# A change to a kernel

A Trainium2 kernel in raw Bass. Each change is traced through the code before it is run; then its result is given, and at the end why.

## The inputs

From the reference program:

~~~python
D_MODEL = 2048
BATCH = 1
SEQ = 256
DEPTH = 1
CTX_LEN = 256
GRID_W = 64
MLA_HEADS = 8
QK_NOPE_DIM = 128
QK_ROPE_DIM = 64
V_HEAD_DIM = 128
Q_LORA_RANK = 512
KV_LORA_RANK = 256
MLA_WIDTH = MLA_HEADS * V_HEAD_DIM
ATTN_SCALE = (QK_NOPE_DIM + QK_ROPE_DIM) ** -0.5
ROPE_BASE = 10000.0
Q_BLOCK = 128
CONV_WIDTH = D_MODEL - MLA_WIDTH
CONV_K = 3
Q_END = Q_LORA_RANK
KV_END = Q_END + KV_LORA_RANK
KR_END = KV_END + QK_ROPE_DIM
IN_COLS = KR_END + 3 * CONV_WIDTH
N_EXPERTS = 32
N_EXPERT_GROUPS = 4
TOPK_GROUPS = 2
TOP_K = 4
EXPERT_FF = 256
SHARED_FF = 512
ROUTED_SCALE = 2.5
N_MOD = 6
NORM_EPS = 1e-6
kernel_name = "hybrid_mla_shortconv_moe_dit_block"
_drawn_inputs = setup_inputs
def setup_inputs(seed: int = 0) -> dict:
    key = jax.random.key(seed)
    ks = jax.random.split(key, 26)
    f32 = jnp.float32
    def nrm(k, shape, s):
        return jax.random.normal(k, shape, f32) * s
    def gain(k, shape):
        return 1.0 + 0.02 * jax.random.normal(k, shape, f32)
    d = D_MODEL
    return {
        "x": nrm(ks[0], (BATCH, SEQ, d), 1.0),
        "c": nrm(ks[1], (BATCH, d), 1.0),
        "ctx": nrm(ks[2], (BATCH, CTX_LEN, d), 1.0),
        "c_ctx": nrm(ks[3], (d,), 1.0),
        "w_mod": nrm(ks[4], (DEPTH, d, N_MOD * d), 0.5 * d ** -0.5),
        "b_mod": nrm(ks[5], (DEPTH, N_MOD * d), 0.02),
        "attn_norm": gain(ks[6], (DEPTH, d)),
        "w_in": nrm(ks[7], (DEPTH, d, IN_COLS), d ** -0.5),
        "q_a_norm": gain(ks[8], (DEPTH, Q_LORA_RANK)),
        "w_q_b": nrm(ks[9], (DEPTH, Q_LORA_RANK, MLA_HEADS * (QK_NOPE_DIM + QK_ROPE_DIM)), Q_LORA_RANK ** -0.5),
        "kv_a_norm": gain(ks[10], (DEPTH, KV_LORA_RANK)),
        "w_kv_b": nrm(ks[11], (DEPTH, KV_LORA_RANK, MLA_HEADS * (QK_NOPE_DIM + V_HEAD_DIM)), KV_LORA_RANK ** -0.5),
        "conv_w": nrm(ks[12], (DEPTH, CONV_K, CONV_WIDTH), CONV_K ** -0.5),
        "o_norm_mla": gain(ks[13], (DEPTH, MLA_WIDTH)),
        "o_norm_conv": gain(ks[14], (DEPTH, CONV_WIDTH)),
        "w_out": nrm(ks[15], (DEPTH, d, d), d ** -0.5),
        "ffn_norm": gain(ks[16], (DEPTH, d)),
        "w_router": nrm(ks[17], (DEPTH, d, N_EXPERTS), d ** -0.5),
        "router_bias": nrm(ks[18], (DEPTH, N_EXPERTS), 0.01),
        "w_exp_gate": nrm(ks[19], (DEPTH, N_EXPERTS, d, EXPERT_FF), d ** -0.5),
        "w_exp_up": nrm(ks[20], (DEPTH, N_EXPERTS, d, EXPERT_FF), d ** -0.5),
        "w_exp_down": nrm(ks[21], (DEPTH, N_EXPERTS, EXPERT_FF, d), EXPERT_FF ** -0.5),
        "w_sh_gate": nrm(ks[22], (DEPTH, d, SHARED_FF), d ** -0.5),
        "w_sh_up": nrm(ks[23], (DEPTH, d, SHARED_FF), d ** -0.5),
        "w_sh_down": nrm(ks[24], (DEPTH, SHARED_FF, d), SHARED_FF ** -0.5),
        "final_norm": gain(ks[25], (d,)),
    }
def setup_inputs(seed=0):
    import zlib
    import numpy as np
    out = dict(_drawn_inputs(seed))
    spreads = {}
    factors = {'attn_norm': 3.251,
     'q_a_norm': 7.341,
     'o_norm_mla': 3.425,
     'o_norm_conv': 3.056,
     'final_norm': 2.717}
    for name, (base, spread) in spreads.items():
        noise = np.random.default_rng([zlib.crc32(name.encode()), seed]).standard_normal(out[name].shape)
        drawn = base * np.exp(spread * noise) if base else spread * noise
        out[name] = __import__('jax').numpy.asarray(drawn.astype(out[name].dtype))
    for name, factor in factors.items():
        out[name] = (out[name] * factor).astype(out[name].dtype)
    return out
~~~

## The kernel

This version passes the check below. Parts that the changes do not touch are left out, as marked.

~~~python
from contextlib import ExitStack
import numpy as np
import concourse.bass as bass
from concourse import mybir
from concourse.alu_op_type import AluOpType as ALU
ACT = mybir.ActivationFunctionType
AX = mybir.AxisListType
F32 = mybir.dt.float32
BF16 = mybir.dt.bfloat16
I32 = mybir.dt.int32
P = 128
D = 2048
T = 256
KC = D // P
HEADS, NOPE, ROPE, VD = 8, 128, 64, 128
QL, KVL = 512, 256
CW = D - HEADS * VD
KR0 = QL + KVL
CONV0 = KR0 + ROPE
NE, NG, FF = 32, 4, 256
EPS = 1e-6
SCALE = float(NOPE + ROPE) ** -0.5
GRID_W = 64
ROUTED_SCALE = 2.5
TOP_K = 4
SLOTS = 64
PASSES = T // SLOTS
BIG = 1e30
C_ID, C_ONE, C_ROTQ, C_DUP, C_ROTK = 0, 128, 256, 384, 512
C_COS, C_SIN, C_SEL2, C_SUM4, C_TRI, C_IOTA, C_LOW, C_HALF = 640, 896, 1152, 1160, 1192, 1320, 1384, 1400
NCONST = 1401
V_AN, V_QN, V_KN, V_CW, V_OM, V_OC, V_FN = 0, 16, 20, 22, 46, 54, 62
NVEC = 78
# ... lines 34 to 61 left out
def block_kernel(nc, x, c, ctx_in, c_ctx, w_mod, b_mod, attn_norm, w_in, q_a_norm, w_q_b, kv_a_norm, w_kv_b,
                 conv_w, o_norm_mla, o_norm_conv, w_out, ffn_norm, w_router, router_bias,
                 w_exp_gate, w_exp_up, w_exp_down, w_sh_gate, w_sh_up, w_sh_down, final_norm, consts, out):
    with ExitStack() as stack:
        def sb(name, shape, dt=F32):
            return stack.enter_context(nc.sbuf_tensor(name, shape, dt))
        def sem(name):
            return stack.enter_context(nc.semaphore(name))
# ... lines 70 to 77 left out
        modT = sb("modT", [P, 96, 2])
# ... lines 79 to 90 left out
        amul2 = sb("amul2", [P, KC])
# ... lines 92 to 102 left out
        more = sb("more", [P, NE // 2], I32)
# ... lines 104 to 115 left out
        down = [slot[4 + u].rearrange("p (k n) -> p k n", k=2) for u in range(2)]
# ... lines 117 to 143 left out
        xg = nreg[:, 0:2048].rearrange("p (c s) -> p c s", c=KC)
# ... lines 145 to 150 left out
        before, iota = cst[:, C_TRI:C_TRI + P], cst[:, C_IOTA:C_IOTA + SLOTS]
        low = cst[:, C_LOW:C_LOW + NG * NG].rearrange("p (a b) -> p a b", a=NG)
        ps = stack.enter_context(nc.psum_tensor("ps", [P, 8, 512], F32))
# ... lines 154 to 181 left out
                                                  sem("hT_dve"))
        split_act, split_ready = sem("split_act"), sem("split_ready")
        rt_rows, rt_copied, rt_full, rt_sig, mask_ready, rank_full, rank_ready = (
            sem("rt_rows"), sem("rt_copied"), sem("rt_full"), sem("rt_sig"), sem("mask_ready"), sem("rank_full"),
            sem("rank_ready"))
        sh_gate, sh_up, sh_silu, sh_act, sh_down = (sem("sh_gate"), sem("sh_up"), sem("sh_silu"), sem("sh_act"),
                                                          sem("sh_down"))
        gu_in = [sem(f"gu_in{q}") for q in range(4)]
        gu_used = [sem(f"gu_used{q}") for q in range(4)]
        down_in, down_used = sem("down_in"), [sem(f"down_used{u}") for u in range(2)]
        pick_ready, pickw_ready, gx_full, gx_act, gx_dve, pickT_full, pickT_out = (
            sem("pick_ready"), sem("pickw_ready"), sem("gx_full"), sem("gx_act"), sem("gx_dve"), sem("pickT_full"),
            sem("pickT_out"))
        gu_full, silu_done, act_ready, actT_full, actT_out, dn_full, ye_out, sc_full, y_add = (
            sem("gu_full"), sem("silu_done"), sem("act_ready"), sem("actT_full"), sem("actT_out"), sem("dn_full"),
            sem("ye_out"), sem("sc_full"), sem("y_add"))
        mean_sq, root, mean_wide, root_wide = sem("mean_sq"), sem("root"), sem("mean_wide"), sem("root_wide")
        fin_h, fin_sq, fin_done, stored = sem("fin_h"), sem("fin_sq"), sem("fin_done"), sem("stored")
        v_step = sem("v_step")
# ... lines 201 to 206 left out
        wu = w_exp_up[0].rearrange("e (c p) n -> p e c n", p=P)
        wd = w_exp_down[0].rearrange("e (c p) n -> p e c n", p=P)
        sg = w_sh_gate[0].rearrange("(c p) n -> p c n", p=P)
        su = w_sh_up[0].rearrange("(c p) n -> p c n", p=P)
        sd = w_sh_down[0].rearrange("(c p) n -> p c n", p=P)
        def k_of(s, k):
            return slot[s].rearrange("p (k n) -> p k n", k=k)
        FIRST = 0
        MOD_SLOTS = [0, 1, 2, 5]
        W_OUT = [(n, half) for n in range(4) for half in (1, 0)]
        USES = 10
        WO_USE = [(j % 3, USES + j // 3 + 1) for j in range(len(W_OUT))]
        SH_USE = [14, 14, 13, 1, 1, 5]
        block = stack.enter_context(nc.Block())
        @block.sync
        def _(sp):
# ... lines 223 to 231 left out
            def load_mod(g, u):
                for half in range(2):
                    s = MOD_SLOTS[2 * u + half]
                    sp.dma_start(k_of(s, 8), wm[:, 8 * half:8 * half + 8, bass.ds(g * 512, 512)])\
                      .then_inc(w_full[s], 16)
# ... lines 237 to 250 left out
            def load_group(i, u):
                for q in range(4):
                    if q == 3:
                        sp.wait_ge(mod_rows, 4 * i + u + 8)
                    elif not (i is FIRST and u == 0):
                        sp.wait_ge(m_used[q], 4 * i + u)
                    sp.dma_start(mslot[q], wm[:, 4 * q:4 * q + 4, bass.ds((4 * i + u + 8) * 512, 512)])\
                      .then_inc(m_full[q], 16)
            def load_conv(i, s, col):
                sp.dma_start(k_of(s, KC), wi[:, :, bass.ds(col + i * 256, 256)]).then_inc(w_full[s], 16)
            sp.wait_ge(q_full, 2)
            load_conv(0, 0, CONV0 + CW)
# ... lines 263 to 289 left out
            sp.dma_start(wr[:, :, :], w_router[0].rearrange("(c p) n -> p c n", p=P)).then_inc(router_in, 16)
            sp.dma_start(rb[:, :], router_bias.to_broadcast([P, NE])).then_inc(router_in, 16)
            for j, ((n, half), (s, use)) in enumerate(zip(W_OUT, WO_USE)):
                if j < 3:
# ... lines 294 to 308 left out
            sp.wait_ge(split_ready, 2)
            sp.dma_start(k_of(3, KC), su[:, :, FF:2 * FF]).then_inc(w_full[3], 16)
            def load_quarter(i, q):
                for u in range(2):
                    for g, src in ((0, wg), (1, wu)):
                        sp.dma_start(gu[:, q, u, g, :, :].rearrange("p k n -> p (k n)").rearrange("p (k n) -> p k n", k=4),
                                     src[:, bass.ds(2 * i + u, 1), 4 * q:4 * q + 4, :]
                                     .rearrange("p a c n -> p (a c) n")).then_inc(gu_in[q], 16)
            def load_down(i):
                for u in range(2):
                    if i is not FIRST:
                        sp.wait_ge(down_used[u], i)
                    sp.dma_start(down[u], wd[:, bass.ds(2 * i + u, 1), :, :].rearrange("p a c n -> p (a c) n"))\
                      .then_inc(down_in, 16)
            sp.wait_ge(sh_gate, 2)
            load_quarter(0, 0)
            sp.wait_ge(sh_up, 2)
            load_quarter(0, 1)
            sp.wait_ge(sh_gate, 4)
            load_quarter(0, 2)
            sp.wait_ge(sh_up, 4)
            load_quarter(0, 3)
            sp.wait_ge(sh_down, 16)
            load_down(FIRST)
            with sp.Fori(1, NE // 2) as i:
                for q in range(4):
                    sp.wait_ge(gu_used[q], i)
                    load_quarter(i, q)
                load_down(i)
            sp.wait_ge(gu_used[0], NE // 2)
            sp.dma_start(gainB, final_norm.rearrange("(a d) -> a d", a=1).to_broadcast([P, D])).then_inc(gain_in, 16)
            for t in range(2):
# ... lines 341 to 344 left out
        def _(pool):
            nc.gpsimd.memset(csT[:, :, :], 0.0).then_inc(zeroed, 1)
            nc.gpsimd.memset(upad[:, :, :], 0.0).then_inc(zeroed, 1)
            roots = [0]
            def power(v):
                roots[0] += 1
                pool.wait_ge(mean_sq, roots[0])
                nc.gpsimd.tensor_tensor(v, v, cst[:, C_HALF:C_HALF + 1].to_broadcast(list(v.shape)), ALU.pow)\
                    .then_inc(root, 1)
            power(tiny[:, 8:12])
            pool.wait_ge(mods_ready, 1)
            for m in range(8):
                if m >= 2:
                    pool.wait_ge(diag_used, m - 1)
                for j in range(4):
                    at = (2 if m < 4 else 5) * KC + 4 * (m % 4) + j
                    ins = nc.gpsimd.tensor_scalar(diag[:, m % 2, 128 * j:128 * j + 128], ident, modT[:, at, 0:1],
                                                  None, ALU.mult)
                ins.then_inc(diag_ready, 1)
            for at in (10, 11, 14, 15):
                power(stat[:, at:at + 1])
        @block.tensor
        def _(pe):
            def mm(o, l, r, start, stop):
                return nc.tensor.matmul(o, l, r, start=start, stop=stop)
# ... lines 370 to 374 left out
            def mod_cols_of(n, b):
                pe.wait_ge(part_full, n + 1)
                if n is not FIRST:
                    pe.wait_ge(modT_done, n)
                for j in range(4):
                    ins = mm(ps[:, 5, 8 * b + 2 * j:8 * b + 2 * j + 2], part[:, b, 128 * j:128 * j + 128], sel2,
                             True, True)
                ins.then_inc(mod_cols, 1)
            def first_groups(i, first):
                for u in range(2):
                    if not first:
# ... lines 386 to 440 left out
            mm(ps[:, 2, :], cst[:, C_DUP:C_DUP + P], krs[:, :], True, True)
            mm(ps[:, 3, 0:T], cst[:, C_ROTK:C_ROTK + P], krs[:, 0:T], True, True).then_inc(kr_mm, 1)
            pe.wait_ge(mean_wide, 2)
            pe.wait_ge(kr_done, 1)
            pe.wait_ge(kv_out, 2)
            def conv_blocks(i, s, first_bank):
                pe.wait_ge(w_full[s], 16 * i + 16 * 6)
                w = k_of(s, KC)
                for m in range(2):
                    for k in range(KC):
                        ins = mm(ps[:, first_bank + m, 0:T], w[:, k, 128 * m:128 * m + 128], nT[:, k, 0:T],
                                 k == 0, k == KC - 1)
                    ins.then_inc(conv_full, 1)
            def group_rows(i, u):
                for k in range(KC):
                    q = k // 4
                    if k % 4 == 0:
                        pe.wait_ge(m_full[q], 16 * (4 * i + u) + 16)
                    ins = mm(ps[32 * (k % 4):32 * (k % 4) + 32, 6 + u % 2, :], csT[:, k, :], mslot[q][:, k % 4, :],
                             k < 4, k >= 12)
                    if k % 4 == 3:
                        ins.then_inc(m_used[q] if q < 3 else mod_rows, 1)
# ... lines 463 to 479 left out
            def project(j, width, steps):
                if j >= 4:
                    pe.wait_ge(proj_dve if j % 2 else proj_act, (j - 4) // 2 + 1)
                for n, (ls, r) in enumerate(steps):
                    for u, l in enumerate(ls):
                        rows_ = slice(P // len(ls) * u, P // len(ls) * (u + 1))
                        ins = mm(ps[rows_, j % 4, 0:width], l, r, n == 0, n == len(steps) - 1)
                ins.then_inc(proj_full, 1)
            def rotate(p):
                pe.wait_ge(proj_act, 3 * (p // 2) + p % 2 + 1)
                if p >= 2:
                    pe.wait_ge(qr_ready, p - 1)
                mm(ps[:, 6 + p % 2, 0:T], cst[:, C_ROTQ:C_ROTQ + P], qraw[:, p % 2, :], True, True).then_inc(rot_full, 1)
            pe.wait_ge(q_ready, 1)
            for s in range(2):
# ... lines 495 to 517 left out
            for m in range(8):
                pe.wait_ge(diag_ready, m + 1)
                if m >= 2:
                    pe.wait_ge(gate_done, m - 1)
                mm(ps[:, 6 + m % 2, :], ones, diag[:, m % 2, :], True, True).then_inc(diag_used, 1)
            pe.wait_ge(proj_act, 14)
            pe.wait_ge(proj_dve, 14)
            def scores(n):
                h, t = n // 2, n % 2
                r = 64 * (h % 2)
                if n >= 2:
                    pe.wait_ge(exp_done, n - 1)
                mm(ps[:, n % 2, :], qnT[:, h, 128 * t:128 * t + 128], knT[:, h, :], True, False)
                mm(ps[:, n % 2, :], qrT[r:r + 64, h // 2, 128 * t:128 * t + 128], krT[r:r + 64, :], False, True)\
                    .then_inc(score_full, 1)
            def head_square(h):
                if h == 0:
                    pe.wait_ge(gate_done, 8)
                pe.wait_ge(msq, h + 1)
                mm(ps[:, 7, 0:T], ones, sqr[:, h % 4, :], h == 0, h == 7).then_inc(msq_used, 1)
# ... lines 538 to 594 left out
            for t in range(2):
                ins = mm(ps[:, 5, 32 * t:32 * t + 32], part[:, 0, 128 * t:128 * t + 128], sum4, True, True)
            ins.then_inc(rt_full, 1)
            for u in range(2):
# ... lines 599 to 608 left out
                if u == 0:
                    pe.wait_ge(mask_ready, 1)
                    mm(ps[:, 5, 0:32], before, mask[:, 0, :], True, True)
                    mm(ps[:, 5, 32:64], ones, mask[:, 0, :], True, False)
                    mm(ps[:, 5, 32:64], before, mask[:, 1, :], False, True)
                    mm(ps[:, 5, 64:96], ones, mask[:, 0, :], True, False)
                    mm(ps[:, 5, 64:96], ones, mask[:, 1, :], False, True).then_inc(rank_full, 1)
                    pe.wait_ge(rank_ready, 1)
                w = k_of(4 + u, 2)
                pe.wait_ge(w_full[4 + u], 16 * SH_USE[4 + u])
                pe.wait_ge(sh_act, 2 * u + 2)
                for j in range(8):
                    t, m = j // 4, j % 4
                    if 8 * u + j >= 4:
                        pe.wait_ge(y_add, 8 * u + j - 3)
                    for k in range(2):
                        ins = mm(ps[:, 4 + m, :], shT[:, k, 128 * t:128 * t + 128], w[:, k, 512 * m:512 * m + 512],
                                 k == 0, k == 1)
                    ins.then_inc(sh_down, 1)
            def pair_pass(i, t, last):
                pe.wait_ge(pick_ready, t + 1)
                for b in range(4):
                    if b >= 2:
                        pe.wait_ge((gx_act, gx_dve)[b % 2], 2 * t + 1)
                    for j in range(4):
                        k = 4 * b + j
                        for n in range(6):
                            ins = mm(ps[:, b % 2, 128 * j:128 * j + 128], parts[n % 3][:, n // 3, 128 * k:128 * k + 128],
                                     pick[:, n // 3, :], n == 0, n == 5)
                    ins.then_inc(gx_full, 1)
                pe.wait_ge(pickw_ready, t + 1)
                for j in range(2):
                    ins = nc.tensor.transpose(ps[:, 3, 128 * j:128 * j + 128], pickw[:, j, :], ident)
                ins.then_inc(pickT_full, 1)
                for q in range(4):
                    pe.wait_ge(gu_in[q], 64 * i + 64)
                    pe.wait_ge((gx_act, gx_dve)[q % 2], 2 * t + (q // 2 + 1))
                    for k in range(4):
                        for u in range(2):
                            ins = mm(ps[64 * u:64 * u + 64, 2, :], xg[:, 4 * q + k, 64 * u:64 * u + 64],
                                     gu[:, q, u, :, k, :], q == 0 and k == 0, q == 3 and k == 3)
                    if q == 3:
                        ins.then_inc(gu_full, 1)
                    elif last:
                        ins.then_inc(gu_used[q], 1)
                pe.wait_ge(act_ready, t + 1)
                for k in range(2):
                    ins = nc.tensor.transpose(ps[:, 3, 256 + 128 * k:384 + 128 * k], act[:, 1, 128 * k:128 * k + 128], ident)
                    if k == 0 and last:
                        ins.then_inc(gu_used[3], 1)
                ins.then_inc(actT_full, 1)
                pe.wait_ge(down_in, 32 * i + 32)
                pe.wait_ge(actT_out, t + 1)
                def scatter(n):
                    pe.wait_ge(ye_out, 4 * t + (n + 1))
                    for h in range(2):
                        m = 2 * n + h
                        pe.wait_ge(y_add, 8 * t + (16 + max(m - 1, 0)))
                        ins = mm(ps[:, 6 + h, :], pickT[:, 128 * h:128 * h + 128], ye[:, 512 * n:512 * n + 512], True, True)
                        if n == 2 and h == 0 and last:
                            ins.then_inc(down_used[1], 1)
                    ins.then_inc(sc_full, 1)
                for n in range(4):
                    if n >= 2:
                        pe.wait_ge(ye_out, 4 * t + (n - 1))
                    for k in range(2):
                        for u in range(2):
                            ins = mm(ps[64 * u:64 * u + 64, 4 + n % 2, :], actT[:, k, 64 * u:64 * u + 64],
                                     down[u][:, k, 512 * n:512 * n + 512], k == 0, k == 1)
                            if n == 3 and k == 1 and u == 0 and last:
                                ins.then_inc(down_used[0], 1)
                    ins.then_inc(dn_full, 1)
                    if n == 0:
                        pe.wait_ge(pickT_out, t + 1)
                    else:
                        scatter(n - 1)
                scatter(3)
            passes = pe.alloc_register("pe_passes")
            pe.reg_mov(passes, 0)
            pe.wait_ge(rank_ready, 1)
            pe.wait_ge(y_add, 16)
            with pe.Fori(0, NE // 2) as i:
                extra = pe.value_load(more[0:1, bass.ds(i, 1)], min_val=0, max_val=PASSES - 1)
                with pe.If(extra > 0):
                    with pe.Fori(1, extra + 1):
                        pair_pass(i, pe.snap(passes, min_val=0, max_val=64), False)
                        pe.reg_add(passes, passes, 1)
                pair_pass(i, pe.snap(passes, min_val=0, max_val=64), True)
                pe.reg_add(passes, passes, 1)
        @block.scalar
        def _(sc):
            def copy(o, i_):
                return nc.scalar.activation(o, i_, ACT.Copy)
            sc.wait_ge(small_in, 16 * 11)
            nc.scalar.activation(csil[:, :], crow[:, :], ACT.Silu).then_inc(silu_c, 1)
            sc.wait_ge(x_in, 16)
            for t in range(2):
                nc.scalar.activation(nreg[:, 2048 * t:2048 * t + 2048], xres[:, t, :], ACT.Square,
                                     accum_out=stat[:, t:t + 1]).then_inc(squares, 1)
            sc.wait_ge(ctx_ld, 16)
            for t in range(2):
                nc.scalar.activation(nreg[:, 2048 * t + 4096:2048 * t + 6144], ctxs[:, t, :], ACT.Square,
                                     accum_out=stat[:, t + 2:t + 3]).then_inc(squares, 1)
            def rows_out(n, bank, b, first):
                sc.wait_ge(mod_rows, n + 1)
                if not first:
                    sc.wait_ge(mod_cols, n - 1)
                copy(part[:, b, :], ps[:, bank, :]).then_inc(part_full, 1)
            rows_out(0, 6, 0, True)
            rows_out(1, 7, 1, True)
            with sc.Fori(1, 4) as i:
                rows_out(2 * i, 6, 0, False)
                rows_out(2 * i + 1, 7, 1, False)
            sc.wait_ge(amul_ready, 1)
            for k in range(KC):
                sc.wait_ge(xT_full, k + 1)
                nc.scalar.activation(nT[:, k, T:2 * T], ps[:, 2 * (k % 2) + 1, 0:T], ACT.Identity, bias=modT[:, k, 1:2],
                                     scale=amul[:, k, 1:2]).then_inc(nT_ctx, 1)
            for m in range(4):
                sc.wait_ge(q_full, m + 1)
# ... lines 729 to 735 left out
            def square_root(v):
                wide[0] += 1
                sc.wait_ge(mean_wide, wide[0])
                nc.scalar.activation(v, v, ACT.Sqrt).then_inc(root_wide, 1)
# ... lines 740 to 771 left out
            def exponentials(n):
                sc.wait_ge(neg_max, n + 1)
                if n >= 2:
                    sc.wait_ge(pT_full, n - 1)
                nc.scalar.activation(prob[:, n % 2, :], ps[:, n % 2, :], ACT.Exp, bias=stat[:, 4 + n % 2:5 + n % 2],
                                     scale=SCALE, accum_out=stat[:, 6 + n % 2:7 + n % 2]).then_inc(exp_done, 1)
            def head_square(h):
                sc.wait_ge(o_out, h + 1)
                if h >= 4:
                    sc.wait_ge(msq_used, h - 3)
                nc.scalar.activation(sqr[:, h % 4, :], oT[:, h, :], ACT.Square).then_inc(msq, 1)
            sc.wait_ge(csq_used, 8)
            exponentials(0)
            for n in range(2 * HEADS):
# ... lines 786 to 791 left out
                copy(pT[:, h % 2, :, 128 * (n % 2):128 * (n % 2) + 128],
                     ps[:, 2 + n % 2, :].rearrange("p (k q) -> p k q", k=4)).then_inc(pT_out, 1)
                if n % 2 and h:
                    head_square(h - 1)
            head_square(HEADS - 1)
# ... lines 797 to 801 left out
            for b in range(0, 8, 2):
                sc.wait_ge(hT_full, b + 1)
                for k in (2 * b, 2 * b + 1):
                    ins = nc.scalar.activation(hT[:, k, :], ps[:, b % 4, T * (k % 2):T * (k % 2) + T], ACT.Identity,
                                               bias=modT[:, 3 * KC + k, 0:1], scale=amul2[:, k:k + 1])
                ins.then_inc(hT_act, 1)
            sc.wait_ge(hT_full, 8)
# ... lines 809 to 811 left out
            nc.scalar.activation(sig[:, :, :], ps[:, 5, 0:64].rearrange("p (t e) -> p t e", t=2), ACT.Sigmoid)\
                .then_inc(rt_sig, 1)
            for t in range(2):
                copy(parts[0][:, t, :], xh[:, t, :]).then_inc(split_act, 1)
            for n in range(4):
                sc.wait_ge(sh_gate, n + 1)
                if n >= 2:
                    sc.wait_ge(sh_act, n - 1)
                nc.scalar.activation(shS[:, n % 2, :], ps[:, n % 2, 0:T], ACT.Silu).then_inc(sh_silu, 1)
            def pair_pass(t):
                for b in (0, 2):
                    sc.wait_ge(gx_full, 4 * t + (b + 1))
                    for j in range(4):
                        k = 4 * b + j
                        ins = nc.scalar.activation(xg[:, k, :], ps[:, b % 2, 128 * j:128 * j + 128], ACT.Identity,
                                                   bias=modT[:, 3 * KC + k, 0:1], scale=amul2[:, k:k + 1])
                    ins.then_inc(gx_act, 1)
                sc.wait_ge(pickT_full, t + 1)
                copy(pickT[:, :], ps[:, 3, 0:256]).then_inc(pickT_out, 1)
                sc.wait_ge(gu_full, t + 1)
                nc.scalar.activation(act[:, 0, :], ps[:, 2, 0:FF], ACT.Silu).then_inc(silu_done, 1)
                sc.wait_ge(actT_full, t + 1)
                copy(actT[:, :, :].rearrange("p k s -> p (k s)"), ps[:, 3, 256:512]).then_inc(actT_out, 1)
                for n in range(4):
                    sc.wait_ge(dn_full, 4 * t + (n + 1))
                    copy(ye[:, 512 * n:512 * n + 512], ps[:, 4 + n % 2, :]).then_inc(ye_out, 1)
            passes = sc.alloc_register("act_passes")
            sc.reg_mov(passes, 0)
            sc.wait_ge(rank_ready, 1)
            with sc.Fori(0, NE // 2) as i:
                extra = sc.value_load(more[0:1, bass.ds(i, 1)], min_val=0, max_val=PASSES - 1)
                with sc.If(extra > 0):
                    with sc.Fori(1, extra + 1):
                        pair_pass(sc.snap(passes, min_val=0, max_val=64))
                        sc.reg_add(passes, passes, 1)
                pair_pass(sc.snap(passes, min_val=0, max_val=64))
                sc.reg_add(passes, passes, 1)
            for t in range(2):
                sc.wait_ge(fin_h, t + 1)
                nc.scalar.activation(hT.rearrange("p c t -> p (c t)")[:, 2048 * t:2048 * t + 2048], xres[:, t, :],
                                     ACT.Square, accum_out=stat[:, 12 + t:13 + t]).then_inc(fin_sq, 1)
        @block.vector
        def _(ve):
            V = nc.vector
            steps = [0]
            def link(ins):
                steps[0] += 1
                ins.then_inc(v_step, 1)
                ve.wait_ge(v_step, steps[0])
            roots = [0]
            wide = [0]
            def rsqrt_wide(o, i_, n):
                V.tensor_scalar(o, i_, 1.0 / n, EPS, ALU.mult, ALU.add).then_inc(mean_wide, 1)
                wide[0] += 1
                ve.wait_ge(root_wide, wide[0])
                link(V.reciprocal(o, o))
            def rsqrt(o, i_, n):
                V.tensor_scalar(o, i_, 1.0 / n, EPS, ALU.mult, ALU.add).then_inc(mean_sq, 1)
                roots[0] += 1
                ve.wait_ge(root, roots[0])
# ... lines 872 to 880 left out
            for t in range(2):
                V.tensor_scalar(xs[:, t, :], xres[:, t, :], tiny[:, 8 + t:9 + t], None, ALU.mult).then_inc(xs_ready, 1)
            for t in range(2):
                V.tensor_scalar(ctxs[:, t, :], ctxs[:, t, :], tiny[:, 10 + t:11 + t], None, ALU.mult).then_inc(xs_ready, 1)
            def cols_out(n, b):
                ve.wait_ge(mod_cols, n + 1)
                V.tensor_copy(modT[:, bass.ds(4 * n, 4), :], ps[:, 5, 8 * b:8 * b + 8].rearrange("p (c v) -> p c v", v=2))\
                    .then_inc(modT_done, 1)
# ... lines 889 to 894 left out
            V.scalar_tensor_tensor(out=amul[:, :, :], in0=modT[:, 16:32, :], scalar=1.0,
                                   in1=vecT[:, V_AN:V_AN + KC].unsqueeze(2).to_broadcast([P, KC, 2]),
                                   op0=ALU.add, op1=ALU.mult).then_inc(amul_ready, 1)
            ve.wait_ge(amul_ready, 1)
            for k in range(KC):
# ... lines 900 to 917 left out
            link(V.tensor_tensor(krs[:, 0:T], ps[:, 3, 0:T], sinT, ALU.mult))
            V.tensor_tensor(krT[:, 0:T], krT[:, 0:T], krs[:, 0:T], ALU.add).then_inc(kr_done, 1)
            ve.wait_ge(q_out, 4)
            ve.wait_ge(kv_out, 2)
# ... lines 922 to 929 left out
                def tap(j, m):
                    return vecT[:, bass.ds(V_CW + 8 * j + m + 2 * i, 1)]
# ... lines 932 to 956 left out
            V.scalar_tensor_tensor(out=amul2[:, :].rearrange("p (c a) -> p c a", a=1), in0=modT[:, 64:80, 0:1], scalar=1.0,
                                   in1=vecT[:, V_FN:V_FN + KC].rearrange("p (c a) -> p c a", a=1),
                                   op0=ALU.add, op1=ALU.mult).then_inc(mods_ready, 1)
            def rope(p):
                ve.wait_ge(rot_full, p + 1)
                ve.wait_ge(proj_act, 3 * (p // 2) + p % 2 + 1)
                link(V.tensor_tensor(ycv[:, p % 2, :], ps[:, 6 + p % 2, 0:T], sinT, ALU.mult))
                link(V.tensor_tensor(qrT[:, p, :], qraw[:, p % 2, :], cosT, ALU.mult))
                V.tensor_tensor(qrT[:, p, :], qrT[:, p, :], ycv[:, p % 2, :], ALU.add).then_inc(qr_ready, 1)
            for j in range(1, 28, 2):
                ve.wait_ge(proj_full, j + 1)
# ... lines 968 to 987 left out
            def maximum(n):
                ve.wait_ge(score_full, n + 1)
                link(V.tensor_reduce(tiny[:, 16 + n % 2:17 + n % 2], ps[:, n % 2, :], AX.X, ALU.max))
                V.tensor_scalar(stat[:, 4 + n % 2:5 + n % 2], tiny[:, 16 + n % 2:17 + n % 2], -SCALE, None, ALU.mult)\
                    .then_inc(neg_max, 1)
            def head_out(h):
                ve.wait_ge(o_full, h + 1)
                V.tensor_copy(oT[:, h, :], ps[:, 4 + 2 * (h % 2), 0:T]).then_inc(o_out, 1)
            maximum(0)
            for n in range(2 * HEADS):
# ... lines 998 to 1003 left out
                link(V.reciprocal(inverse, stat[:, 6 + n % 2:7 + n % 2]))
                V.tensor_scalar(prob[:, n % 2, :], prob[:, n % 2, :], inverse, None, ALU.mult).then_inc(p_ready, 1)
                if n % 2 and n > 1:
                    head_out(n // 2 - 1)
# ... lines 1008 to 1021 left out
            for t in range(2):
                ve.wait_ge(hsq, t + 1)
                rsqrt(stat[:, 10 + t:11 + t], stat[:, 8 + t:9 + t], D)
                V.tensor_scalar(xh[:, t, :], xres[:, t, :], stat[:, 10 + t:11 + t], None, ALU.mult).then_inc(xh_ready, 1)
            for b in range(1, 8, 2):
                ve.wait_ge(hT_full, b + 1)
# ... lines 1028 to 1076 left out
            link(V.tensor_tensor(sel[:, :, :], sel[:, :, :], scan[:, 1, :, :], ALU.mult))
            V.tensor_tensor(mask[:, :, :], mask[:, :, :], sel[:, :, :], ALU.add).then_inc(mask_ready, 1)
            ve.wait_ge(mask_ready, 1)
            link(V.tensor_tensor(comb[:, :, :], sig[:, :, :], mask[:, :, :], ALU.mult))
# ... lines 1081 to 1093 left out
            link(V.scalar_tensor_tensor(out=rank[:, 0, :, :], in0=ps[:, 5, 0:64].rearrange("p (t e) -> p t e", t=2),
                                        scalar=1.0, in1=mask[:, :, :], op0=ALU.add, op1=ALU.mult))
            link(V.tensor_scalar(rank[:, 0, :, :], rank[:, 0, :, :], -1.0, None, ALU.add))
            for n in range(1, PASSES):
                V.tensor_scalar(rank[:, n, :, :], rank[:, 0, :, :], -float(SLOTS * n), None, ALU.add)
            pairs = cnt.rearrange("p (i u) -> p i u", u=2)
            big = scan[:, 0, 1, 0:16]
            link(V.tensor_tensor(big.unsqueeze(2), pairs[:, :, 0:1], pairs[:, :, 1:2], ALU.max))
            acc, one = scan[:, 1, 0, 0:16], scan[:, 1, 1, 0:16]
            link(V.tensor_scalar(acc, big, SLOTS + 0.5, None, ALU.is_gt))
            for n in range(2, PASSES):
                link(V.tensor_scalar(one, big, SLOTS * n + 0.5, None, ALU.is_gt))
                link(V.tensor_tensor(acc, acc, one, ALU.add))
            V.tensor_copy(more[:, :], acc).then_inc(rank_ready, 1)
            for u in range(2):
                for m in range(2):
# ... lines 1110 to 1115 left out
                for j in range(8):
                    t, m = j // 4, j % 4
                    ve.wait_ge(sh_down, 8 * u + j + 1)
                    y = yacc[:, t, 512 * m:512 * m + 512]
                    if u == 0:
                        V.tensor_copy(y, ps[:, 4 + m, :]).then_inc(y_add, 1)
                    else:
                        ve.wait_ge(y_add, j + 1)
                        V.tensor_tensor(y, y, ps[:, 4 + m, :], ALU.add).then_inc(y_add, 1)
            def pair_pass(i, t, n):
                for j in range(2):
                    for u in range(2):
                        ins = V.tensor_scalar(pick[:, j, 64 * u:64 * u + 64], iota,
                                              slots[:, bass.ds(n * (2 * NE) + j * NE + 2 * i + u, 1)], None, ALU.is_equal)
                ins.then_inc(pick_ready, 1)
                for j in range(2):
                    for u in range(2):
                        ins = V.tensor_scalar(pickw[:, j, 64 * u:64 * u + 64], iota,
                                              slots[:, bass.ds(n * (2 * NE) + j * NE + 2 * i + u, 1)],
                                              weights[:, bass.ds(j * NE + 2 * i + u, 1)], ALU.is_equal, ALU.mult)
                ins.then_inc(pickw_ready, 1)
                for b in (1, 3):
                    ve.wait_ge(gx_full, 4 * t + (b + 1))
                    for j in range(4):
                        k = 4 * b + j
                        ins = V.tensor_scalar(xg[:, k, :], ps[:, b % 2, 128 * j:128 * j + 128], amul2[:, k:k + 1],
                                              modT[:, 3 * KC + k, 0:1], ALU.mult, ALU.add)
                    ins.then_inc(gx_dve, 1)
                ve.wait_ge(silu_done, t + 1)
                V.tensor_tensor(act[:, 1, :], ps[:, 2, FF:2 * FF], act[:, 0, :], ALU.mult).then_inc(act_ready, 1)
                for m in range(8):
                    h, q = m % 2, m // 2
                    if h == 0:
                        ve.wait_ge(sc_full, 4 * t + (q + 1))
                    y = yacc[:, h, 512 * q:512 * q + 512]
                    V.tensor_tensor(y, y, ps[:, 6 + h, :], ALU.add).then_inc(y_add, 1)
                ve.wait_ge(y_add, 8 * t + 24)
            slots = rank[:, :, :, :].rearrange("p n t e -> p (n t e)")
            weights = comb[:, :, :].rearrange("p t e -> p (t e)")
            passes = ve.alloc_register("dve_passes")
            ve.reg_mov(passes, 0)
            ve.wait_ge(y_add, 16)
            ve.wait_ge(rank_ready, 1)
            with ve.Fori(0, NE // 2) as i:
                extra = ve.value_load(more[0:1, bass.ds(i, 1)], min_val=0, max_val=PASSES - 1)
                with ve.If(extra > 0):
                    with ve.Fori(1, extra + 1) as n:
                        pair_pass(i, ve.snap(passes, min_val=0, max_val=64), n)
                        ve.reg_add(passes, passes, 1)
                pair_pass(i, ve.snap(passes, min_val=0, max_val=64), 0)
                ve.reg_add(passes, passes, 1)
            for t in range(2):
                link(V.tensor_tensor(yacc[:, t, :], yacc[:, t, :], gfB, ALU.mult))
                V.tensor_tensor(xres[:, t, :], xres[:, t, :], yacc[:, t, :], ALU.add).then_inc(fin_h, 1)
            ve.wait_ge(gain_in, 16)
            for t in range(2):
                ve.wait_ge(fin_sq, t + 1)
                rsqrt(stat[:, 14 + t:15 + t], stat[:, 12 + t:13 + t], D)
                V.scalar_tensor_tensor(out=xres[:, t, :], in0=xres[:, t, :], scalar=stat[:, 14 + t:15 + t],
                                       in1=gainB, op0=ALU.mult, op1=ALU.mult).then_inc(fin_done, 1)
_INS = ["x", "c", "ctx", "c_ctx", "w_mod", "b_mod", "attn_norm", "w_in", "q_a_norm", "w_q_b", "kv_a_norm", "w_kv_b",
        "conv_w", "o_norm_mla", "o_norm_conv", "w_out", "ffn_norm", "w_router", "router_bias",
        "w_exp_gate", "w_exp_up", "w_exp_down", "w_sh_gate", "w_sh_up", "w_sh_down", "final_norm"]
def kernel(**inputs):
    import concourse.bacc as _bacc
    from concourse.bass_utils import run_bass_kernel_spmd as _run
    nc = _bacc.Bacc("TRN2", target_bir_lowering=False, num_devices=1)
    arrays = {f"in_{name}": np.ascontiguousarray(inputs[name]) for name in _INS}
    arrays["in_consts"] = constants()
    args = [nc.dram_tensor(name, a.shape, F32, kind="ExternalInput").ap() for name, a in arrays.items()]
    args.append(nc.dram_tensor("out", (1, T, D), F32, kind="ExternalOutput").ap())
    block_kernel(nc, *args)
    r = _run(nc, [arrays], core_ids=[0])
    return r.results[0]["out"]
~~~

## The check

Each version is built for the chip and then run in the instruction-level simulator with its race detector on. The run must end, and the outputs must be finite and agree with the reference within bounds. A version can fail by a data race, a semaphore race, a deadlock, NaN or inf, wrong values, a read of memory that it has not written, or a refusal by the build. The simulator fills memory that was never written with NaN and refuses most reads of bytes that still belong to an earlier tile.

## Change 1, to the kernel above

~~~diff
--- before.py
+++ after.py
@@ -188,7 +188,8 @@
                                                           sem("sh_down"))
         gu_in = [sem(f"gu_in{q}") for q in range(4)]
         gu_used = [sem(f"gu_used{q}") for q in range(4)]
-        down_in, down_used = sem("down_in"), [sem(f"down_used{u}") for u in range(2)]
+        down_in = [sem(f"down_in{n}") for n in range(4)]
+        down_used = [sem(f"down_used{n}") for n in range(4)]
         pick_ready, pickw_ready, gx_full, gx_act, gx_dve, pickT_full, pickT_out = (
             sem("pick_ready"), sem("pickw_ready"), sem("gx_full"), sem("gx_act"), sem("gx_dve"), sem("pickT_full"),
             sem("pickT_out"))
@@ -315,11 +316,13 @@
                                      src[:, bass.ds(2 * i + u, 1), 4 * q:4 * q + 4, :]
                                      .rearrange("p a c n -> p (a c) n")).then_inc(gu_in[q], 16)
             def load_down(i):
-                for u in range(2):
+                for n in range(4):
                     if i is not FIRST:
-                        sp.wait_ge(down_used[u], i)
-                    sp.dma_start(down[u], wd[:, bass.ds(2 * i + u, 1), :, :].rearrange("p a c n -> p (a c) n"))\
-                      .then_inc(down_in, 16)
+                        sp.wait_ge(down_used[n], i)
+                    for u in range(2):
+                        sp.dma_start(down[u][:, :, 512 * n:512 * n + 512],
+                                     wd[:, bass.ds(2 * i + u, 1), :, 512 * n:512 * n + 512]
+                                     .rearrange("p a c n -> p (a c) n")).then_inc(down_in[n], 16)
             sp.wait_ge(sh_gate, 2)
             load_quarter(0, 0)
             sp.wait_ge(sh_up, 2)
@@ -625,9 +628,10 @@
                         ins = mm(ps[:, 4 + m, :], shT[:, k, 128 * t:128 * t + 128], w[:, k, 512 * m:512 * m + 512],
                                  k == 0, k == 1)
                     ins.then_inc(sh_down, 1)
-            def pair_pass(i, t, last):
-                pe.wait_ge(pick_ready, t + 1)
-                for b in range(4):
+            def gather(t, banks, last=False):
+                for b in banks:
+                    if b == 0:
+                        pe.wait_ge(pick_ready, t + 1)
                     if b >= 2:
                         pe.wait_ge((gx_act, gx_dve)[b % 2], 2 * t + 1)
                     for j in range(4):
@@ -635,7 +639,10 @@
                         for n in range(6):
                             ins = mm(ps[:, b % 2, 128 * j:128 * j + 128], parts[n % 3][:, n // 3, 128 * k:128 * k + 128],
                                      pick[:, n // 3, :], n == 0, n == 5)
+                            if last and b == j == n == 0:
+                                ins.then_inc(gu_used[3], 1)
                     ins.then_inc(gx_full, 1)
+            def pair_pass(i, t, last, ahead=True):
                 pe.wait_ge(pickw_ready, t + 1)
                 for j in range(2):
                     ins = nc.tensor.transpose(ps[:, 3, 128 * j:128 * j + 128], pickw[:, j, :], ident)
@@ -651,13 +658,14 @@
                         ins.then_inc(gu_full, 1)
                     elif last:
                         ins.then_inc(gu_used[q], 1)
+                if ahead:
+                    gather(t + 1, (0, 1), last)
                 pe.wait_ge(act_ready, t + 1)
                 for k in range(2):
                     ins = nc.tensor.transpose(ps[:, 3, 256 + 128 * k:384 + 128 * k], act[:, 1, 128 * k:128 * k + 128], ident)
-                    if k == 0 and last:
-                        ins.then_inc(gu_used[3], 1)
                 ins.then_inc(actT_full, 1)
-                pe.wait_ge(down_in, 32 * i + 32)
+                if ahead:
+                    gather(t + 1, (2, 3))
                 pe.wait_ge(actT_out, t + 1)
                 def scatter(n):
                     pe.wait_ge(ye_out, 4 * t + (n + 1))
@@ -665,17 +673,18 @@
                         m = 2 * n + h
                         pe.wait_ge(y_add, 8 * t + (16 + max(m - 1, 0)))
                         ins = mm(ps[:, 6 + h, :], pickT[:, 128 * h:128 * h + 128], ye[:, 512 * n:512 * n + 512], True, True)
-                        if n == 2 and h == 0 and last:
-                            ins.then_inc(down_used[1], 1)
+                        if n < 3 and h == 0 and last:
+                            ins.then_inc(down_used[n + 1], 1)
                     ins.then_inc(sc_full, 1)
                 for n in range(4):
+                    pe.wait_ge(down_in[n], 32 * i + 32)
                     if n >= 2:
                         pe.wait_ge(ye_out, 4 * t + (n - 1))
                     for k in range(2):
                         for u in range(2):
                             ins = mm(ps[64 * u:64 * u + 64, 4 + n % 2, :], actT[:, k, 64 * u:64 * u + 64],
                                      down[u][:, k, 512 * n:512 * n + 512], k == 0, k == 1)
-                            if n == 3 and k == 1 and u == 0 and last:
+                            if n == 1 and k == u == 0 and last:
                                 ins.then_inc(down_used[0], 1)
                     ins.then_inc(dn_full, 1)
                     if n == 0:
@@ -686,15 +695,20 @@
             passes = pe.alloc_register("pe_passes")
             pe.reg_mov(passes, 0)
             pe.wait_ge(rank_ready, 1)
+            gather(0, range(4))
             pe.wait_ge(y_add, 16)
-            with pe.Fori(0, NE // 2) as i:
+            def extra_passes(i):
                 extra = pe.value_load(more[0:1, bass.ds(i, 1)], min_val=0, max_val=PASSES - 1)
                 with pe.If(extra > 0):
-                    with pe.Fori(1, extra + 1):
+                    with pe.Fori(0, extra):
                         pair_pass(i, pe.snap(passes, min_val=0, max_val=64), False)
                         pe.reg_add(passes, passes, 1)
+            with pe.Fori(0, NE // 2 - 1) as i:
+                extra_passes(i)
                 pair_pass(i, pe.snap(passes, min_val=0, max_val=64), True)
                 pe.reg_add(passes, passes, 1)
+            extra_passes(NE // 2 - 1)
+            pair_pass(NE // 2 - 1, pe.snap(passes, min_val=0, max_val=64), True, ahead=False)
         @block.scalar
         def _(sc):
             def copy(o, i_):
@@ -818,34 +832,44 @@
                 if n >= 2:
                     sc.wait_ge(sh_act, n - 1)
                 nc.scalar.activation(shS[:, n % 2, :], ps[:, n % 2, 0:T], ACT.Silu).then_inc(sh_silu, 1)
-            def pair_pass(t):
-                for b in (0, 2):
-                    sc.wait_ge(gx_full, 4 * t + (b + 1))
-                    for j in range(4):
-                        k = 4 * b + j
-                        ins = nc.scalar.activation(xg[:, k, :], ps[:, b % 2, 128 * j:128 * j + 128], ACT.Identity,
-                                                   bias=modT[:, 3 * KC + k, 0:1], scale=amul2[:, k:k + 1])
-                    ins.then_inc(gx_act, 1)
+            def tokens_out(t, b):
+                sc.wait_ge(gx_full, 4 * t + (b + 1))
+                for j in range(4):
+                    k = 4 * b + j
+                    ins = nc.scalar.activation(xg[:, k, :], ps[:, b % 2, 128 * j:128 * j + 128], ACT.Identity,
+                                               bias=modT[:, 3 * KC + k, 0:1], scale=amul2[:, k:k + 1])
+                ins.then_inc(gx_act, 1)
+            def pair_pass(t, ahead=True):
                 sc.wait_ge(pickT_full, t + 1)
                 copy(pickT[:, :], ps[:, 3, 0:256]).then_inc(pickT_out, 1)
                 sc.wait_ge(gu_full, t + 1)
                 nc.scalar.activation(act[:, 0, :], ps[:, 2, 0:FF], ACT.Silu).then_inc(silu_done, 1)
+                if ahead:
+                    tokens_out(t + 1, 0)
                 sc.wait_ge(actT_full, t + 1)
                 copy(actT[:, :, :].rearrange("p k s -> p (k s)"), ps[:, 3, 256:512]).then_inc(actT_out, 1)
+                if ahead:
+                    tokens_out(t + 1, 2)
                 for n in range(4):
                     sc.wait_ge(dn_full, 4 * t + (n + 1))
                     copy(ye[:, 512 * n:512 * n + 512], ps[:, 4 + n % 2, :]).then_inc(ye_out, 1)
             passes = sc.alloc_register("act_passes")
             sc.reg_mov(passes, 0)
             sc.wait_ge(rank_ready, 1)
-            with sc.Fori(0, NE // 2) as i:
+            tokens_out(0, 0)
+            tokens_out(0, 2)
+            def extra_passes(i):
                 extra = sc.value_load(more[0:1, bass.ds(i, 1)], min_val=0, max_val=PASSES - 1)
                 with sc.If(extra > 0):
-                    with sc.Fori(1, extra + 1):
+                    with sc.Fori(0, extra):
                         pair_pass(sc.snap(passes, min_val=0, max_val=64))
                         sc.reg_add(passes, passes, 1)
+            with sc.Fori(0, NE // 2 - 1) as i:
+                extra_passes(i)
                 pair_pass(sc.snap(passes, min_val=0, max_val=64))
                 sc.reg_add(passes, passes, 1)
+            extra_passes(NE // 2 - 1)
+            pair_pass(sc.snap(passes, min_val=0, max_val=64), ahead=False)
             for t in range(2):
                 sc.wait_ge(fin_h, t + 1)
                 nc.scalar.activation(hT.rearrange("p c t -> p (c t)")[:, 2048 * t:2048 * t + 2048], xres[:, t, :],
@@ -1122,27 +1146,36 @@
                     else:
                         ve.wait_ge(y_add, j + 1)
                         V.tensor_tensor(y, y, ps[:, 4 + m, :], ALU.add).then_inc(y_add, 1)
-            def pair_pass(i, t, n):
+            def picks(i, n):
                 for j in range(2):
                     for u in range(2):
                         ins = V.tensor_scalar(pick[:, j, 64 * u:64 * u + 64], iota,
                                               slots[:, bass.ds(n * (2 * NE) + j * NE + 2 * i + u, 1)], None, ALU.is_equal)
                 ins.then_inc(pick_ready, 1)
+            def weighted_picks(i, n):
                 for j in range(2):
                     for u in range(2):
                         ins = V.tensor_scalar(pickw[:, j, 64 * u:64 * u + 64], iota,
                                               slots[:, bass.ds(n * (2 * NE) + j * NE + 2 * i + u, 1)],
                                               weights[:, bass.ds(j * NE + 2 * i + u, 1)], ALU.is_equal, ALU.mult)
                 ins.then_inc(pickw_ready, 1)
-                for b in (1, 3):
-                    ve.wait_ge(gx_full, 4 * t + (b + 1))
-                    for j in range(4):
-                        k = 4 * b + j
-                        ins = V.tensor_scalar(xg[:, k, :], ps[:, b % 2, 128 * j:128 * j + 128], amul2[:, k:k + 1],
-                                              modT[:, 3 * KC + k, 0:1], ALU.mult, ALU.add)
-                    ins.then_inc(gx_dve, 1)
+            def tokens_out(t, b):
+                ve.wait_ge(gx_full, 4 * t + (b + 1))
+                for j in range(4):
+                    k = 4 * b + j
+                    ins = V.tensor_scalar(xg[:, k, :], ps[:, b % 2, 128 * j:128 * j + 128], amul2[:, k:k + 1],
+                                          modT[:, 3 * KC + k, 0:1], ALU.mult, ALU.add)
+                ins.then_inc(gx_dve, 1)
+            def pair_pass(t, ahead):
+                if ahead:
+                    picks(*ahead)
+                    ve.wait_ge(pickT_full, t + 1)
+                    weighted_picks(*ahead)
                 ve.wait_ge(silu_done, t + 1)
                 V.tensor_tensor(act[:, 1, :], ps[:, 2, FF:2 * FF], act[:, 0, :], ALU.mult).then_inc(act_ready, 1)
+                if ahead:
+                    tokens_out(t + 1, 1)
+                    tokens_out(t + 1, 3)
                 for m in range(8):
                     h, q = m % 2, m // 2
                     if h == 0:
@@ -1154,16 +1187,30 @@
             weights = comb[:, :, :].rearrange("p t e -> p (t e)")
             passes = ve.alloc_register("dve_passes")
             ve.reg_mov(passes, 0)
+            left = ve.alloc_register("dve_left")
+            ve.wait_ge(rank_ready, 1)
+            def extra_of(i):
+                return ve.value_load(more[0:1, bass.ds(i, 1)], min_val=0, max_val=PASSES - 1)
+            first = extra_of(0)
+            picks(0, first)
+            weighted_picks(0, first)
+            tokens_out(0, 1)
+            tokens_out(0, 3)
             ve.wait_ge(y_add, 16)
-            ve.wait_ge(rank_ready, 1)
-            with ve.Fori(0, NE // 2) as i:
-                extra = ve.value_load(more[0:1, bass.ds(i, 1)], min_val=0, max_val=PASSES - 1)
+            def extra_passes(i):
+                extra = extra_of(i)
                 with ve.If(extra > 0):
-                    with ve.Fori(1, extra + 1) as n:
-                        pair_pass(i, ve.snap(passes, min_val=0, max_val=64), n)
+                    ve.reg_mov(left, extra)
+                    with ve.Fori(0, extra):
+                        ve.reg_add(left, left, -1)
+                        pair_pass(ve.snap(passes, min_val=0, max_val=64), (i, ve.snap(left, min_val=0, max_val=PASSES - 2)))
                         ve.reg_add(passes, passes, 1)
-                pair_pass(i, ve.snap(passes, min_val=0, max_val=64), 0)
+            with ve.Fori(0, NE // 2 - 1) as i:
+                extra_passes(i)
+                pair_pass(ve.snap(passes, min_val=0, max_val=64), (i + 1, extra_of(i + 1)))
                 ve.reg_add(passes, passes, 1)
+            extra_passes(NE // 2 - 1)
+            pair_pass(ve.snap(passes, min_val=0, max_val=64), None)
             for t in range(2):
                 link(V.tensor_tensor(yacc[:, t, :], yacc[:, t, :], gfB, ALU.mult))
                 V.tensor_tensor(xres[:, t, :], xres[:, t, :], yacc[:, t, :], ALU.add).then_inc(fin_h, 1)
~~~

### Trace

1. The diff, hunk by hunk.
   - Semaphores: `down_in` becomes 4, `down_used` becomes 4.
   - SP: `load_down` loads 512-column slices of `down[u]`, two DMAs per slice.
   - PE: `gather` is split out (banks 0 and 1, `parts`, `pick`, `gx_full`). `gu_used[3]` moves to the first gather matmul. The gather for pass t+1 is placed inside pass t. `down_in[n]` is waited per slice and `down_used` moves. The last pair is peeled.
   - ACT: `tokens_out` is split out, run ahead, and the loop peeled.
   - DVE: `picks`, `weighted_picks` and `tokens_out` run ahead. Slice order becomes descending through register `left`. The first picks move before `y_add` 16.

2. Do the `down` slices arrive whole? Each i adds 2*16 = 32 to `down_in[n]`, and PE waits `32 * i + 32`: 32, then 256 at i=7, 512 at i=15. Both DMAs share a semaphore, but the next pair is gated by `down_used[n] >= i`, so 32(i+1) means both landed. The Trainium skill's DMA page says only the full count means landed, and that is what is awaited. Destination and source are both [128, 2, 512]; `a` has size 1, so the merge is legal.

3. Is a slice released too early? PE order is down 0, wait `pickT_out`, down 1, scatter 0, down 2, scatter 1, down 3, scatter 2, scatter 3. Slot 0 is released on the first matmul of down 1. Slots 1, 2 and 3 are released on the h=0 matmul of scatter 0, 1 and 2, each after down 1, 2 and 3. The Trainium skill's TensorE page states that matmuls complete in program order, so each increment covers the readers. SP needs `down_used[n]` up to 15; `last` passes of i=0..14 give 15.

4. Is `gu_used[3]` short, since the final pass has `ahead=False`? It gets one increment for i=0..14, 15 in all; `load_quarter(15, 3)` needs 15. `gu_used[0]` needs 16 for `gainB`; its increment is in the q loop under `last`, also present at i=15. Extra passes have `last` false, so `gu` stays put. The carrying gather matmul follows every q=3 matmul. These counts agree.

5. PSUM banks 0 and 1 on a middle pass, t=5. `gather(6, (0, 1))` writes bank 0 last read by `tokens_out(5, 2)`, the 12th `gx_act`; PE waited `2*5+2 = 12` at q=2. Bank 1 was covered by `gx_dve` 12 at q=3. `gather(6, (2, 3))` waits `gx_act` 13 and `gx_dve` 13, given by `tokens_out(6, 0)` and `tokens_out(6, 1)`. `gx_full` reaches 25, 26, 27, 28, and the readers wait for exactly 25, 27 (ACT) and 26, 28 (DVE). No bank is shared by two engines at once.

6. `xg` has one copy: can pass 6's tokens overwrite pass 5's? Its readers are the gate/up matmuls, finished at `gu_full` 6. ACT waits that before silu and `tokens_out(6, 0)`. DVE waits `silu_done` 6, and also `gx_full` 26, which PE raises after those matmuls. Ordered on both sides.

7. `pick` and `pickw`. DVE rewrites `pick` at the start of pass 5; its last readers belong to gather(5), and DVE awaited `gx_full` 24 in `tokens_out(5, 3)` during pass 4. `pickw` is rewritten after `ve.wait_ge(pickT_full, t + 1)`, after both transposes. PE awaits `pick_ready` 7 for gather 6 and `pickw_ready` 6 for pass 5. The initial calls supply count 1 of each.

8. Does the interleave lock up? In pass t PE does transposes, gate/up, gather 0 and 1, wait `act_ready`, transposes, gather 2 and 3, wait `actT_out`. DVE's early `picks` needs only the previous pass's adds. ACT reaches silu after `pickT_full` and `gu_full`, then takes block 0, waits `actT_full`, copies, and takes block 2. PE raises `actT_full` before gather 2 and needs only `tokens_out(t+1, 0)`, already possible. DVE does `act`, token blocks 1 and 3, then the adds. DVE's block 3 needs `gx_full` 4t+8, which needs block 1 freed by DVE itself beforehand. PE's `actT_out` comes before ACT's block 2. Every wait points backwards.

9. Start-up. `gather(0, range(4))` now precedes PE's `y_add` 16. It touches banks 0 and 1 only; their shared-expert readers ended by `sh_act` 4, which PE awaited for the down matmuls. DVE's first `picks` follows the add that awaited `sh_down` 16, so all shared matmuls are done before `pick` or `xg` is written. PE takes b=2 after `gx_act` 1, from ACT's pre-loop call, and b=3 after `gx_dve` 1, from DVE's call before its own `y_add` wait. `more` and `rank` are guarded by `rank_ready` on all three engines. `weights` was written before that on DVE; the lines after `comb` are left out, but their place before the first picks is unchanged in program order.

10. Slice order with `left`. With extra=3: picks 3 initially, then the loop picks 2, 1, 0, and the final pass uses 0 while picking (i+1, extra(i+1)). Four passes use 3, 2, 1, 0, the same set as before. With extra=0 the one pass uses 0. `left` lies in 0..2, matching `PASSES - 2`. Highest index is 3*64 + 32 + 31 = 255 of 256; i+1 reaches 15. PE and ACT run extra+1 passes too.

11. Buffers of the rest of a pass. Bank 3 low half: `pickT_out` was awaited before the next pass; high half: `actT_out`. Silu precedes `act_ready`, so ACT's `pickT` copy ends before PE writes the high half. Bank 2: PE awaited `act_ready` before the next gate/up. Banks 4 and 5: scatter(3) awaited the last `ye_out`. Banks 6 and 7: `y_add` counts are unchanged, 8 per pass. `pickT`, `actT` and `ye` are rewritten only after later PE signals.

12. Longer lifetimes of `pick` and `xg` matter if either shares bytes with `ye`, `act` or `actT`. Those declarations are left out and cannot be checked. New operands keep their engines and memories; five more semaphores cannot be totalled from the printed lines.

13. Weighing: no ordering or counting fault was found. The riskiest access is the early write of single-buffered `xg` for pass t+1, closed by `sc.wait_ge(gu_full, t + 1)` and, on DVE, `ve.wait_ge(silu_done, t + 1)`. The remaining doubt is hidden aliasing and builder limits. The forecast is a pass.

Verdict before the run: it passes the check (chance of passing: 87 in 100).

### Result

The version passed the check.

## Why change 1 passed

A near version deadlocked:

~~~text
DeadlockException: Deadlock detected!
simulate(): machine quiescent with 7 timeline(s) still parked — deadlock:
  The program has branches, so an instruction said to be still to come may never run.
  Core 0: SP is stuck at I-456 (DMACopy, kernel.py:342): gu_used0 (Sem202) is 15 and must be >= 16. Everything found on this core that adds to it has run; PE I-2328 (Matmult, kernel.py:372) is the last in program order.
  Core 0: ACT is stuck at I-4716 (EventSemaphore, just after kernel.py:875): barrier_Pool_Activation_PE_DVE_SP_release (Sem97) is 0 and must be >= 1. PL I-4725 (EventSemaphore) would add 4, but comes 5 instructions after I-512, where PL is stuck.
[cut]
~~~

From that version to this one:

~~~diff
--- before.py
+++ after.py
@@ -709,5 +709,5 @@
                 pe.reg_add(passes, passes, 1)
             extra_passes(NE // 2 - 1)
-            pair_pass(NE // 2 - 1, pe.snap(passes, min_val=0, max_val=64), False, ahead=False)
+            pair_pass(NE // 2 - 1, pe.snap(passes, min_val=0, max_val=64), True, ahead=False)
         @block.scalar
         def _(sc):
~~~

The easiest place to break was the peeled last pair. `Fori(0, NE // 2 - 1)` now covers i = 0..14, and the sixteenth release must come from the call outside it. SP still executes `sp.wait_ge(gu_used[0], NE // 2)` before loading `gainB`.

The increment `ins.then_inc(gu_used[q], 1)` stands under `elif last`. The peeled call `pair_pass(NE // 2 - 1, ..., True, ahead=False)` therefore supplies number 16. `ahead=False` removes only the gathers for a next pass, and with them `gu_used[3]`, which stops at 15. That is enough, because `load_quarter(15, 3)` waits for 15.

The near version passed `False` there. Its message matches: SP stuck because `gu_used0 (Sem202) is 15 and must be >= 16`, with everything found on the core that adds to it already run. ACT is reported parked at a release barrier, likely a consequence. `down_used` does not expose the slip: its highest wait is also 15.

The deciding rule comes from the code: a wait needs increments that add up to at least its threshold. The message confirms it.

The run-ahead itself is kept in order by `sc.wait_ge(gu_full, t + 1)` and `ve.wait_ge(silu_done, t + 1)` before `xg` is overwritten. No run shows a version without those waits.

The trace in hindsight. The forecast was right. Step 4 decided it: it counted 16 for `gu_used[0]` with `last` true at i=15, against 15 for `gu_used[3]`, the very count that the near version misses.

Step 8's "needs only `tokens_out(t+1, 0)`" holds for block 2 alone, not for the whole call. `gather(t + 1, (2, 3))` at b = 3 also waits `gx_dve` for 2(t+1)+1, so it needs DVE's `tokens_out(t+1, 1)` too. That block follows `act_ready` and waits on `gx_full` 4(t+1)+2, which PE raises earlier, so no cycle results.

Steps 9 and 12 rest partly on left-out lines. The pass settles, for the simulator, step 12's doubts about shared bytes and five more semaphores; it settles nothing about the chip.

To carry over. When a loop's last trip is peeled and its release increments hang on a flag such as `last`, recount every semaphore against its highest wait, including waits after the loop in another engine's stream.
